# A change to a kernel

A Trainium2 kernel in raw Bass. Each change is traced through the code before it is run; then its result is given, and at the end why.

## The inputs

From the reference program:

~~~python
D_MODEL = 1024
BATCH = 1
SEQ = 256
DEPTH = 1
CHUNK = 64
N_MIXERS = 3
PLE_DIM = 256
D_FF = 4 * D_MODEL
NORM_EPS = 1e-6
SSM_GROUP = 16
SSM_GROUPS = D_MODEL // SSM_GROUP
SSM_STATE = 64
DT_MIN = 1e-3
DT_MAX = 1e-1
CONV_WIDTH = 3
FOX_HEAD_DIM = 64
FOX_HEADS = D_MODEL // FOX_HEAD_DIM
Q_BLOCK = 128
N_SSM_LAYERS = len(range(0, DEPTH, N_MIXERS))
N_CONV_LAYERS = len(range(1, DEPTH, N_MIXERS))
N_FOX_LAYERS = len(range(2, DEPTH, N_MIXERS))
DEPTH_2 = 2
GRID_W = 64
CTX_LEN = 256
HEAD_DIM = 64
BRANCH_WIDTH = D_MODEL // 2
FOURIER_GROUP_DIM = 64
FOURIER_GROUPS = BRANCH_WIDTH // FOURIER_GROUP_DIM
CONV_WIDTH_2 = BRANCH_WIDTH
CONV_KERNEL = 31
GQA_Q_HEADS = BRANCH_WIDTH // HEAD_DIM
GQA_GROUP = 4
GQA_KV_HEADS = GQA_Q_HEADS // GQA_GROUP
DIFF_QK_DIM = HEAD_DIM
DIFF_V_DIM = 2 * HEAD_DIM
DIFF_HEADS = BRANCH_WIDTH // DIFF_V_DIM
N_BRANCH = 4
FFN_HIDDEN = -(-8 * D_MODEL // (3 * 256)) * 256
ROPE_BASE = 10000.0
AXIS_ROT_DIM = HEAD_DIM // 2
EPS = 1e-6
def setup_inputs(seed=0):
    out = dict(first_inputs(seed))
    for name, value in second_inputs(seed + 1).items():
        if name != "x":
            out[name + "_2"] = value
    return out
def setup_inputs(seed=0):
    import zlib
    import numpy as np
    out = dict(_drawn_inputs(seed))
    spreads = {}
    factors = {'norm_ple': 8.0,
     'ssm_lam_re': 8.0,
     'ssm_lam_im': 2.874,
     'ssm_log_dt': 2.889,
     'ssm_b_re': 3.976,
     'ssm_b_im': 3.963,
     'ssm_c_re': 4.088,
     'ssm_c_im': 3.996,
     'norm_mix_2': 8.0,
     'conv_b_2': 8.0,
     'conv_ln_g_2': 8.0,
     'conv_ln_b_2': 8.0,
     'q_norm_2': 8.0,
     'k_norm_2': 8.0,
     'lam_q1_2': 4.267,
     'lam_k1_2': 3.067,
     'lam_q2_2': 3.862,
     'lam_k2_2': 5.504,
     'diff_norm_2': 8.0,
     'norm_ffn_2': 6.947,
     'final_norm_2': 2.908}
    for name, (base, spread) in spreads.items():
        noise = np.random.default_rng([zlib.crc32(name.encode()), seed]).standard_normal(out[name].shape)
        drawn = base * np.exp(spread * noise) if base else spread * noise
        out[name] = __import__('jax').numpy.asarray(drawn.astype(out[name].dtype))
    for name, factor in factors.items():
        out[name] = (out[name] * factor).astype(out[name].dtype)
    return out
~~~

## The kernel

This version passes the check below. Parts that the changes do not touch are left out, as marked.

~~~python
from contextlib import ExitStack
import numpy as np
import concourse.bass as bass
from concourse import mybir
F32 = mybir.dt.float32
F32R = mybir.dt.float32r
I32 = mybir.dt.int32
ALU = mybir.AluOpType
ACT = mybir.ActivationFunctionType
AX_X = mybir.AxisListType.X
P = 128
D = 1024
KD = D // P
SEQ = 256
CTX = 256
EPS = 1e-6
LN_EPS = 1e-5
FF1 = 4096
GROUPS, GH, STATE = 64, 16, 64
CH = 8
NCH = SEQ // CH
PAIRS = GROUPS // 2
# ... lines 23 to 31 left out
C_ID, C_DFT, C_DIM, C_ROPE, C_EYE, C_SEL, C_END = 0, 128, 640, 896, 1024, 1040, 1072
C_REP, C_CHK, C_ALL = 1072, 1200, 1216
REP, CHK = 128, 256
# ... lines 35 to 61 left out
        self.eng, self.sem, self.n = eng, sem, 0
    def add(self, ins):
        ins.then_inc(self.sem, 1)
        self.n += 1
        return ins
    def value(self):
        return self.n
    def wait(self):
        self.eng.wait_ge(self.sem, self.value())
# ... lines 71 to 75 left out
def build(nc, A, out, spill):
    ctx = ExitStack()
    with ctx:
# ... lines 79 to 91 left out
        def sem(name):
            return ctx.enter_context(nc.semaphore(name))
        const = sb("const", [P, C_END])
        ones = sb("ones", [P, P])
# ... lines 96 to 100 left out
        x, x_at, _ = at("x", [P, KD, SEQ + CTX])
# ... lines 102 to 109 left out
        ident = const[:, C_ID:C_ID + P]
        gb = ctx.enter_context(nc.psum_tensor("gb", [P, 4, 512], F32))
        mb = ctx.enter_context(nc.psum_tensor("mb", [P, 4, 512], F32))
        def area(start, limit):
            o = [start]
            def take(name, shape, dt=F32):
                t, _, e = at(name, shape, dt, offset=o[0])
# ... lines 117 to 122 left out
        xnat = part_a("xnat", [P, 2, D])
        vnat = at("vnat", [P, 4, P], F32, offset=arena0 + 32768)[0]
        cnat = part_a("cnat", [P, 2, 4, P])
        lnat = part_a("lnat", [PAIRS, 4, P])
        part_b = area(arena0, arena0 + 32768)
        F = part_b("F", [P, 2, 8, 2, CH, GH])
        V = part_b("V", [P, NCH, 2, PAIRS])
        w1 = part_b("w1", [P, 4, 2, P])
# ... lines 131 to 136 left out
        sq = part_c("sq", [P, D])
        tE = sq
        gnat = part_c("gnat", [GROUPS, GH])
        grep = part_c("grep", [GROUPS, CH, GH])
        ss = part_c("ss", [P, 4, 2])
        chk = part_c("chk", [P, 2, GH])
        fac = part_c("fac", [P, GROUPS + NCH])
        sine = part_c("sine", [P, 1])
        part_w = area(arena0 + 32768 + 16384, arena0 + 65536)
        Bb = part_w("Bb", [P, 2, PAIRS, GH])
# ... lines 147 to 150 left out
        E = part_d("E", [P, PAIRS, 2, CH, GH])
        toep_at = part_d.mark[0]
        toep = part_d("toep", [P, CH, GROUPS, GH])
        Fg = [F[:, 0], F[:, 1], F2, E[:, 24:32]]
        h32 = at("h32", [NCH, CH, D], F32, offset=arena1)[0]
# ... lines 156 to 158 left out
        S = part_d("S", [P, NCH, 2, PAIRS])
# ... lines 160 to 230 left out
        fhl = part_h("fhl", [P, FH, SEQ + CTX], F32R)
        s_const = sem("identity_loaded")
        s_small = sem("selectors_loaded")
        s_tab = sem("tables_loaded")
        s_pw = sem("powers_ready")
# ... lines 236 to 242 stand in the diff
        s_vt = sem("vectors_transposed")
        s_ct5 = sem("c_transposed")
        s_vc = sem("vectors_copied")
        s_Ctc = sem("c_copied")
        s_lc = sem("lambda_copied")
        s_th = sem("silu_tanh_ready")
        s_gr = sem("mixer_gain_spread")
        s_chk = sem("rstd_by_chunk_ready")
        s_fp5 = sem("factors_multiplied")
        s_fac = sem("factors_copied")
        s_F0 = sem("F_row_zero_copied")
        s_h32 = [sem(f"x_by_chunk_loaded{j}") for j in range(CH // 2)]
# ... lines 255 to 263 left out
        s_act = sem("act_step")
        s_dve = sem("dve_step")
        s_pool = sem("pool_step")
        s_ones = sem("ones_set")
        s_xt = sem("x_transposed")
# ... lines 269 to 277 left out
        s_ss = sem("squares_summed")
        s_U = sem("U_transposed")
# ... lines 280 to 313 left out
        s_x1 = sem("residual_added")
# ... lines 315 to 356 left out
        s_mx = sem("mixed_pair_complete")
        s_mh = sem("mixed_hi")
        s_ml = sem("mixed_lo")
        s_ft = sem("ffn_tanh")
# ... lines 361 to 367 stand in the diff
        s_Bb = sem("b_scaled")
        s_mod = sem("modulation_ready")
        s_res = sem("residual_complete")
        s_squ = sem("square_summed")
# ... lines 372 to 379 left out
        glu = A["ssm_w_glu"][0]
        m1, m2 = A["mlp_w1"][0], A["mlp_w2"][0]
        plw, plg = A["ple_w"][0], A["ple_gate_w"][0]
        wada = A["w_ada_2"]
# ... lines 384 to 387 left out
        p_glu = phase("glu", 8, 4, lambda it, j: cols(glu, it * 512 + (j // 2) * 256 + (0 if j % 2 else D)),
# ... lines 389 to 397 left out
        for l in range(LAYERS):
            win, wf = A["w_in_2"][l], [A[n][l] for n in ("w_four_2", "w_conv_2", "w_gqa_2", "w_diff_2")]
            f1, f3, f2, wo = A["w_ffn1_2"][l], A["w_ffn3_2"][l], A["w_ffn2_2"][l], A["w_out_2"][l]
# ... lines 401 to 404 left out
            def branch(b, l=l, win=win, wf=wf, q=q):
                q["b", b] = phase(f"branch{b}{l}", 8, 4,
                                  lambda it, j: cols(wf[b], it * 512 + (j // 2) * 256) if j % 2 else
                                  cols(win, it * 512 + (COL["gate"] + b * D + (j // 2) * 256)),
# ... lines 409 to 485 left out
        def load(sp, g):
            if g >= RING:
                last = RINGSEQ[g - RING]
                if last[0] == "ada":
                    sp.wait_ge(ada_used, last[1] + 1)
                else:
                    sp.wait_ge(w_ready, 2 * (last[1].m0 + last[2] + 1))
            now = RINGSEQ[g]
            if now[0] == "ada":
                l, b = divmod(now[1], ADA)
                sp.dma_start(rawv(g % RING, KD), cols(wada[l], b * 256)).then_inc(landed[g % RING], 16)
            else:
# ... lines 498 to 503 left out
                sp.dma_start(rawv(g % RING, p.kts[j], p.cols), p.src(it, j)).then_inc(landed[g % RING], 16)
        def toep_dma(sp):
            sp.wait_ge(s_T0, 1)
            sp.wait_ge(s_Kc, 2)
            for j in range(CH - 1):
                low = GH * (CH - 1 - j)
                sp.dma_start(toep[low:P, j, :, :], toep[0:P - low, CH - 1, :, :]).then_inc(s_T, 16)
# ... lines 511 to 519 left out
        ada_acc = [gb[:, 3, 0:256], mb[:, 2, 0:256], mb[:, 3, 0:256], mb[:, 2, 0:256]]
        ada_out = [gb[:, 3, 256:320], mb[:, 2, 256:320], mb[:, 3, 256:320], mb[:, 2, 320:384]]
        def ada_block(pe, n):
            i, (n0, n1) = next((i, g) for i, g in enumerate(GROUPS_ADA) if g[0] <= n < g[1])
# ... lines 524 to 532 left out
        def ada_copy(act, i):
            act.wait_ge(ada_used, GROUPS_ADA[i][1])
            act.wait_ge(s_at, i)
            nc.scalar.copy(adat[:, :], ada_acc[i]).then_inc(s_ac, 1)
        def ada_select(pe, i):
            pe.wait_ge(s_ac, i + 1)
            for b in range(2):
                ins = nc.tensor.matmul(ada_out[i][:, 32 * b:32 * b + 32], adat[:, b * P:b * P + P],
                                       const[:, C_SEL:C_END], start=True, stop=True)
# ... lines 542 to 544 left out
        def _(sp):
            sp.dma_start(const[:, 0:C_DFT], A["consts"][:, 0:C_DFT]).then_inc(s_const, 16)
            vec = [(0, "b_ada_2", 96), (96, "norm_mix", 8), (104, "norm_ffn", 8), (112, "norm_ple", 8),
                   (120, "norm_final", 8)]
            vec3 = [("norm_mix_2", 16), ("norm_ffn_2", 16), ("final_norm_2", 8), ("conv_b_2", 8),
                    ("conv_ln_g_2", 8), ("conv_ln_b_2", 8), ("c_2", 8), ("c_ctx_2", 8), ("diff_norm_2", 2)]
            def rows(name):
                a = A[name]
                if len(a.shape) == 2:
                    a = a.rearrange("l n -> (l n)")
# ... lines 555 to 560 stand in the diff
            nd = 0
            for r, n, k in vec:
                sp.dma_start(vnat[r:r + k, 0, :], rows(n)).then_inc(s_vnat, 16)
                nd += 1
            for l in range(LAYERS):
                sp.dma_start(vnat[0:TAPS * 4, 1 + l, :],
                             A["conv_w_2"][l].rearrange("k (t p) -> (k t) p", p=P)).then_inc(s_vnat, 16)
                nd += 1
            r = 0
            for n, k in vec3:
                sp.dma_start(vnat[r:r + k, 3, :], rows(n)).then_inc(s_vnat, 16)
# ... lines 572 to 574 left out
            for g in range(len(RINGSEQ)):
                if g == TABLES_AT:
                    sp.wait_ge(s_fp5, 1)
                    sp.dma_start(const[:, C_DFT:C_EYE], A["consts"][:, C_DFT:C_EYE]).then_inc(s_tab, 16)
                if g == TOEP_AT:
                    toep_dma(sp)
                for l in range(LAYERS):
                    here = x[:, :, 0:layer_T(l)]
                    if g == L2[l]["zf"].g[1]:
                        sp.wait_ge(s_xf, l + 1)
                        sp.dma_start(spill[:, :, 0:layer_T(l)], here).then_inc(s_xs, 16)
                    if g == L2[l]["b", 3].g[6]:
                        sp.wait_ge(s_xs, 16 * (l + 1))
                        sp.wait_ge(s_ott, l + 1)
                        sp.dma_start(here, spill[:, :, 0:layer_T(l)]).then_inc(s_xd, 16)
                load(sp, g)
            sp.wait_ge(s_out, 16 * 2)
        def unit_view(p, j, T):
            return gb[:, 2 * unit(p, j)[0], 0:T]
        def tview(p, j, nt):
            b = 2 * unit(p, j)[0]
            return gb[:, b:b + 2, :].rearrange("p b (t n) -> p (b t) n", n=256)[:, 0:nt, :]
# ... lines 597 to 612 left out
        def split_hi(act, g, h):
# ... lines 614 to 618 left out
            nc.scalar.copy(split_half(wh, p, j, h), raw_half(p, it, j, h)).then_inc(hi_ready, 1)
# ... lines 620 to 629 left out
        def gemm_act(act, p, evac, before=None, tail=None, split_first=True):
# ... lines 631 to 663 left out
        NORMS = [(1, SEQ, True), (1, SEQ, True)]
# ... lines 665 to 670 left out
        SIX = {n: i + 1 for i, n in enumerate((0, 1, 2, 4, 5, 7, 8))}
        LAST = {0: 1, 1: 2, 2: 3, 4: 4, 5: 6, 7: 7, 8: 9}
        def squares_act(act, n, ring):
            T = SEQ if n == 2 else NORMS[n][1]
            act.wait_ge(s_sp, SIX[n])
            if n in (5, 8):
                act.wait_ge(s_xr, LAST[n] - 1)
                nc.scalar.activation(ring[:, 0, 0:T], x[:, 6, 0:T], ACT.Square)
                act.wait_ge(s_xr, LAST[n])
                nc.scalar.activation(ring[:, 1, 0:T], x[:, 7, 0:T], ACT.Square).then_inc(s_sq, 1)
            else:
                act.wait_ge(s_xr, LAST[n])
                nc.scalar.activation(ring[:, 0:2, 0:T], x[:, 6:8, 0:T], ACT.Square).then_inc(s_sq, 1)
        def norm_act(act, n, src, ring, ready=None):
            kt, T, _ = NORMS[n]
            for k in range(kt):
# ... lines 687 to 689 left out
                nc.scalar.activation(ring[:, k % 4, 0:T], src(k), ACT.Square).then_inc(s_sq, 1)
        def first_norm_pe(pe, late):
            pe.wait_ge(s_sp, SIX[2])
            for t in range(2):
                ts = slice(t * P, t * P + P)
                for i in range(2):
                    nc.tensor.matmul(mb[:, t, 0:1], sqr[:, 2 + i, ts], ones[:, 0:1], start=(i == 0), stop=False)
                nc.tensor.matmul(mb[:, t, 1:2], wsq[:, ts], ones[:, 0:1], start=False, stop=False)
# ... lines 698 to 704 left out
            for t in range(2):
                for i in range(2):
                    nc.tensor.matmul(mb[:, t, 2:3], cxsq[:, 2 + i, t * P:t * P + P], ones[:, 0:1],
                                     start=(i == 0), stop=False)
                for i in range(4):
                    sq = (sqr[:, i, SEQ:SEQ + CTX] if i < 2 else cxsq2[:, i - 2, :])[:, t * P:t * P + P]
# ... lines 711 to 716 stand in the diff
            ins.then_inc(s_rb, 1)
            pe.wait_ge(s_dg1, 1)
# ... lines 719 to 728 stand in the diff
                pe.wait_ge(s_sp, SIX[n])
                for t in range(T // P):
                    for i in range(2):
                        nc.tensor.matmul(mb[:, t, 0:1], ring[:, 2 + i, t * P:t * P + P], ones[:, 0:1],
                                         start=(i == 0), stop=False)
                pe.wait_ge(s_sq, sq0[n] + 1)
                for t in range(T // P):
                    for i in range(2):
                        ins = nc.tensor.matmul(mb[:, t, 0:1], ring[:, i, t * P:t * P + P], ones[:, 0:1],
                                               start=False, stop=(i == 1))
                ins.then_inc(s_squ, 1)
            for k in range(kt if kt > 1 else 0):
                pe.wait_ge(s_sq, sq0[n] + k + 1)
                for t in range(T // P):
                    ins = nc.tensor.matmul(mb[:, t, 0:1], ring[:, k % 4, t * P:t * P + P], ones[:, 0:1],
                                           start=(k == 0), stop=(k == kt - 1))
                ins.then_inc(s_squ, 1)
        def norm_spread_pe(pe, n, dg):
            T = NORMS[n][1]
            pe.wait_ge(s_dg, n + 1)
            for t in range(T // P):
                ins = nc.tensor.matmul(mb[:, 0, t * P:t * P + P], dg[:, t, :], ident, start=True, stop=True)
            ins.then_inc(s_rb, 1)
        def rsqrt(T1, ms, y, t, ib, total, scale, eps, wide=None):
            def step(ins):
                T1.add(ins)
                T1.wait()
            v = nc.vector
            if total is not None:
                step(v.tensor_scalar(ms, total, scale, eps, ALU.mult, ALU.add))
            step(v.tensor_scalar(ib.bitcast(I32), ms.bitcast(I32), 1, None, ALU.arith_shift_right))
            step(v.tensor_scalar(y.bitcast(I32), ib.bitcast(I32), -1.0, 1597463007.0, ALU.mult, ALU.add))
            for i in range(3):
                step(v.tensor_tensor(t, y, y, ALU.mult))
                step(v.scalar_tensor_tensor(t, t, -0.5, ms, ALU.mult, ALU.mult))
                if i == 2 and wide is not None:
                    t, y = (a.unsqueeze(2).to_broadcast([P, a.shape[1], P]) for a in (t, y))
                    T1.add(v.scalar_tensor_tensor(wide, t, 1.5, y, ALU.add, ALU.mult))
                    return
                step(v.scalar_tensor_tensor(y, t, 1.5, y, ALU.add, ALU.mult))
# ... lines 769 to 788 left out
        def rms_head_dve(dve, T1, n, dg, count, eps):
            kt, T, _ = NORMS[n]
# ... lines 791 to 798 left out
            dve.sem_inc(s_dg, 1)
        def first_rms_dve(dve, T1):
# ... lines 801 to 818 left out
            dve.sem_inc(s_dg, 1)
            T1.add(v.tensor_tensor(dg1[:, 0:2, :], wide, y[:, :, 0:1].to_broadcast([P, 2, P]), ALU.mult))
            T1.wait()
            dve.sem_inc(s_dg1, 1)
# ... lines 823 to 833 left out
        def squares(T1, ring, f, nf, ts, more=None):
            if f >= 6:
                T1.wait()
                T1.eng.sem_inc(s_xr, 1)
# ... lines 838 to 855 left out
        def operand_act(act, n, ring, shift=None):
            _, T, _ = NORMS[n]
            for k in range(KD):
                act.wait_ge(s_xn, op0[n] - KD + k + 1)
                if shift is None:
                    nc.scalar.copy(xh[:, k, 0:T], ring[:, k % 4, 0:T]).then_inc(s_xh, 1)
# ... lines 862 to 866 left out
        def norm_dve(dve, T1, n, gain, ring, dg, in_place=False, shift=None):
            _, T, _ = NORMS[n]
# ... lines 869 to 901 left out
        ITEMS = []
# ... lines 903 to 942 left out
        def exponential(act, n, c):
# ... lines 944 to 946 left out
            nc.scalar.activation(probs[:, c % PROBS, 0:nk(n)], gb[:, c % 4, 0:nk(n)], ACT.Exp,
                                 bias=mx[:, 0, c % 8:c % 8 + 1], scale=1.0,
                                 accum_out=mx[:, 1, c % 8:c % 8 + 1]).then_inc(s_ex, 1)
# ... lines 950 to 973 left out
        def grouped_pe(pe, l):
# ... lines 975 to 989 left out
            for i in range(len(mine) + LAG + 1):
                if i < len(mine):
                    _, _, t, h, keys, c0 = ITEMS[mine[i][0]]
# ... lines 993 to 1005 left out
        def grouped_act(act, l):
            mine = pairs(l)
            def copies(n, e):
# ... lines 1009 to 1012 left out
                nc.scalar.copy(gprobt[:, (2 * g + e) % 4, 0:nk(n)], mb[:, n % 2, 0:nk(n)]).then_inc(s_tc, 1)
            for i in range(len(mine) + LAG + 1):
# ... lines 1015 to 1020 left out
                if i >= LAG + 1:
                    n0 = mine[i - LAG - 1][0]
                    _, _, t, h, _, _ = ITEMS[n0]
                    g = pair_index(n0)
                    act.wait_ge(s_go, g + 1)
                    nc.scalar.copy(brh[:, h // 2, t * P:t * P + P], mb[:, 2 + g % 2, 0:P]).then_inc(s_gh, 1)
        def grouped_dve(dve, D1, l):
            mine = pairs(l)
            v = nc.vector
            for i in range(len(mine) + LAG + 2):
# ... lines 1031 to 1035 left out
                if i >= LAG + 2:
                    n0 = mine[i - LAG - 2][0]
                    _, _, t, h, _, _ = ITEMS[n0]
# ... lines 1039 to 1050 left out
        def diff_pe(pe, l):
# ... lines 1052 to 1063 left out
            for i in range(len(mine) + 3):
                if i < len(mine):
                    _, _, t, h, keys, c0 = ITEMS[mine[i]]
# ... lines 1067 to 1081 left out
        def diff_act(act, l):
            mine = items(l, "d")
            for i in range(len(mine) + 3):
# ... lines 1085 to 1089 left out
                if 2 <= i < len(mine) + 2:
# ... lines 1091 to 1094 left out
                    nc.scalar.copy(probt[:, n % 2, 0:nk(n)], mb[:, n % 2, 0:nk(n)]).then_inc(s_tc, 1)
                if i >= 3:
                    n = mine[i - 3]
                    _, _, t, h, _, _ = ITEMS[n]
                    act.wait_ge(s_om, diff_index(n) + 1)
                    nc.scalar.copy(dq[:, t, h * P:h * P + P], mb[:, 2 + n % 2, 0:P]).then_inc(s_on, 1)
# ... lines 1101 to 1124 left out
        def heads_act(act, l, name, nt, more=None, ahead_of=None):
            p = L2[l][name]
            def evac(it, j):
# ... lines 1128 to 1145 left out
                elif name == "zf":
                    nc.scalar.copy(dst[:, 0:nt:2], src[:, 0:nt:2]).then_inc(s_zc, 1)
# ... lines 1148 to 1263 left out
        def branch4(pe, l, b, before=None):
# ... lines 1265 to 1297 left out
        def transposes_pe(pe, l, kind, i0, i1):
            if i0 == 0:
                pe.wait_ge(s_qn, 2 * l + (1 if kind == "g" else 2))
            for i in range(i0, i1):
                src, hi, lo, w, ntk, _ = tlist(l, kind)[i]
# ... lines 1303 to 1349 left out
        def layer_act(act, l):
# ... lines 1351 to 1354 left out
            if l == 0:
                for k, name in enumerate(("q_norm_2", "k_norm_2")):
                    act.dma_start(qkg[:, :, k, :], A[name].partition_broadcast(P)).then_inc(s_qkg, 16)
                for k, name in enumerate(("lam_q1_2", "lam_k1_2", "lam_q2_2", "lam_k2_2")):
                    act.dma_start(lamv[:, k, :].rearrange("p (l n) -> p l n", l=LAYERS),
                                  A[name].partition_broadcast(P)).then_inc(s_qkg, 16)
            gemm_act(act, q["cv"], pair_tanh(act, q["cv"], T, th2))
            if l == 0:
                act.wait_ge(s_lm, 1)
                nc.scalar.activation(st[:, 0, 4:8], st[:, 0, 0:4], ACT.Exp).then_inc(s_le, 1)
# ... lines 1365 to 1368 left out
            def dft_hi(s_):
# ... lines 1370 to 1372 left out
                for f in range(4):
                    nc.scalar.copy(brh[:, f, s_ * SEQ:(s_ + 1) * SEQ], mb[:, f, 0:SEQ]).then_inc(s_brh, 1)
# ... lines 1375 to 1458 left out
        def modulation_part(dve, D1, i):
# ... lines 1460 to 1468 left out
            dve.sem_inc(s_mod, 1)
# ... lines 1470 to 1479 left out
        def lambda_sums(dve, D1):
# ... lines 1481 to 1488 left out
            dve.sem_inc(s_lm, 1)
# ... lines 1490 to 1499 left out
        def layer_dve(dve, D1, l):
# ... lines 1501 to 1522 left out
            dve.sem_inc(s_xf, 1)
# ... lines 1524 to 1643 left out
            def beside_0(pair):
# ... lines 1645 to 1650 left out
                if pair == 2:
                    D1.wait()
                    dve.sem_inc(s_qn, 1)
# ... lines 1654 to 1690 left out
            dve.sem_inc(s_cy, 1)
# ... lines 1692 to 1705 left out
            dve.sem_inc(s_qn, 1)
# ... lines 1707 to 1718 left out
            dve.sem_inc(s_qv, 1)
# ... lines 1720 to 1726 left out
            def merge_heads():
# ... lines 1728 to 1744 left out
                dve.sem_inc(s_oh, 1)
# ... lines 1746 to 1775 left out
            for half in range(2):
                for i in range(1 + half):
                    p, f0 = q["f1", half, i], ffn_pair0(l, half, i)
                    t0 = 4 * 2 * i if half else 0
                    for it in range(p.n // p.body):
                        for j in range(0, p.body, 2):
# ... lines 1782 to 1789 left out
                            dve.sem_inc(drained[unit(p, j + 1)[0]], 1)
                            dve.sem_inc(s_fp, 1)
# ... lines 1792 to 1798 left out
            dve.sem_inc(s_res, 1)
# ... lines 1800 to 1803 left out
                dve.wait_ge(s_brh, n + f + 1)
                nc.vector.scalar_tensor_tensor(dqTl[:, f, 0:T], mb[:, f, 0:T], dgain[:, l:l + 1],
                                               dqTh[:, f, 0:T].bitcast(F32), ALU.mult, ALU.subtract)\
                    .then_inc(s_brl, 1)
# ... lines 1808 to 1821 stand in the diff
            A1.add(nc.scalar.activation(sm[:, 3, :], sm[:, 2, :], ACT.Exp))
            A1.wait()
# ... lines 1824 to 1838 stand in the diff
                    A1.wait()
# ... lines 1840 to 1870 stand in the diff
            act.wait_ge(s_vc, 1)
            act.wait_ge(s_vz, 2)
            A1.add(nc.scalar.activation(sc[:, :, 30:31], vecs[:, V_C:V_C + 8].rearrange("p (k o) -> p k o", o=1),
                                        ACT.Tanh, scale=0.5))
            A1.add(nc.scalar.activation(sc[:, :, 31:32], vecs[:, V_CC:V_CC + 8].rearrange("p (k o) -> p k o", o=1),
                                        ACT.Tanh, scale=0.5))
            A1.wait()
            act.sem_inc(s_th, 1)
            def v_copy(r):
                act.wait_ge(s_w1u, 8 * (r + 1))
                nc.scalar.copy(V[:, :, :, 8 * r:8 * r + 8].rearrange("p c r q -> p q r c"),
                               mb[:, r, :].rearrange("p (q r c) -> p q r c", r=2, c=NCH)).then_inc(s_Vc, 1)
            f_row_zero(2)
            f_row_zero(3)
            for q in range(PAIRS):
# ... lines 1886 to 1888 left out
                nc.scalar.copy(w1[:, q % 4, :, :], gb[:, 1 + q % 2, 0:256].rearrange("p (r m) -> p r m", r=2))\
# ... lines 1890 to 1893 left out
            for i, banks in enumerate((gb[:, 1:3, :], mb[:, 2:4, :])):
                act.wait_ge(s_KT, i + 1)
                nc.scalar.copy(KT[:, 2 * i:2 * i + 2, :, :], banks.rearrange("p b (r n) -> p r b n", r=2))\
                    .then_inc(s_KTc, 1)
            act.wait_ge(s_K, 1)
            lags = toep[:, CH - 1, :, :].rearrange("p (q b) h -> p b q h", b=2)
            for b in range(2):
                nc.scalar.copy(lags[:, b, :, :], mb[:, b, :].rearrange("p (q h) -> p q h", h=GH)).then_inc(s_Kc, 1)
            def gelu_square(d):
                act.wait_ge(s_yv, d + 1)
                nc.scalar.activation(gl[:, d % 2, 1, :], gl[:, d % 2, 0, :], ACT.Square).then_inc(s_y2, 1)
# ... lines 1905 to 1924 left out
            act.dma_start(pnat[:, :, :], A["p"][0, 0].rearrange("(a p) d -> p a d", p=P)).then_inc(s_p, 16)
            operand_act(act, 0, sqr)
            def relu(it, j):
# ... lines 1928 to 1931 left out
                nc.scalar.copy(hidh[:, slice(it * 8 + 2 * j, it * 8 + 2 * j + 2), :], two(pr, j % 2, SEQ)).then_inc(s_rq, 1)
# ... lines 1933 to 1936 left out
            nc.scalar.copy(pth[:, :, :], gb[:, 3, :].rearrange("p (k t) -> p k t", k=2)).then_inc(s_ph, 1)
            act.dma_start(cxnat[:, :, :], A["ctx_2"][0].rearrange("(a p) d -> p a d", p=P)).then_inc(s_cx, 16)
            operand_act(act, 1, sqr)
            def context_copy(it, j):
# ... lines 1941 to 1943 left out
                if 4 * it + j in (5, 7):
                    act.wait_ge(s_cxt, i + 1)
                    nc.scalar.copy(x[:, 4 * i:4 * i + 4, SEQ:SEQ + CTX],
                                   mb[:, 0:2, :].rearrange("p b (k t) -> p (b k) t", k=2)).then_inc(s_cxc, 1)
                if 4 * it + j == 7:
                    act.wait_ge(s_cxc, 2)
                    for i, dst in enumerate((sqr[:, 0:2, SEQ:SEQ + CTX], cxsq2[:, :, :])):
                        nc.scalar.activation(dst, x[:, 4 + 2 * i:6 + 2 * i, SEQ:SEQ + CTX], ACT.Square)\
# ... lines 1952 to 1957 left out
            for a in range(2):
                act.wait_ge(s_ot, a + 1)
                nc.scalar.copy(onat[:, a, :], mb[:, 2 * a:2 * a + 2, :].rearrange("p b n -> p (b n)")).then_inc(s_oc, 1)
# ... lines 1961 to 1963 left out
        def _(pool):
            nc.gpsimd.memset(vnat[:, :, :], 0.0).then_inc(s_vz, 1)
            nc.gpsimd.memset(ones[:, :], 1.0).then_inc(s_ones, 1)
            nc.gpsimd.memset(sc[:, :, :], 0.0).then_inc(s_vz, 1)
            nc.gpsimd.memset(Ct[:, :, :, GH:], 0.0).then_inc(s_vz, 1)
            pool.wait_ge(s_lnat, 16 * 3)
            for ri, name in enumerate(("ssm_b_re", "ssm_b_im")):
# ... lines 1971 to 1981 stand in the diff
            def pstep(ins):
                P1.add(ins)
                P1.wait()
            g_ = nc.gpsimd
            pool.wait_ge(s_pw, 1)
            pstep(g_.tensor_copy(aP[:, 1, :, :], pw[:, CH, :, :]))
            for n, lo in ((1, 2), (2, 3), (4, 5)):
                k = lo - 1 if n == 1 else n
                br, bi = (aP[:, k, ri, :].unsqueeze(1).to_broadcast([P, n, PAIRS]) for ri in range(2))
# ... lines 1991 to 1999 left out
            pool.sem_inc(s_aP, 1)
            pool.wait_ge(s_U, 1)
            nc.gpsimd.memset(toep[:, 0:CH - 1, :, :], 0.0).then_inc(s_T0, 1)
# ... lines 2003 to 2007 left out
            pool.sem_inc(s_sc, 1)
            pool.wait_ge(s_S, 1)
            for p in phases:
                if p is L2[0]["cv"]:
# ... lines 2012 to 2023 left out
                    pool.sem_inc(s_cq, 1)
# ... lines 2025 to 2092 left out
        def _(pe):
            pe.wait_ge(s_const, 16)
            pe.wait_ge(s_ones, 1)
            pe.wait_ge(s_lnat, 16 * 3)
            for a in range(2):
                nc.tensor.transpose(mb[:, 1, 32 * a:32 * a + 32], lnat[:, a, :], ident[0:PAIRS, 0:PAIRS])
            pe.wait_ge(s_ldt, 1)
            nc.tensor.transpose(mb[:, 1, 64:96], lnat[:, 2, :], ident[0:PAIRS, 0:PAIRS]).then_inc(s_lt, 1)
            pe.wait_ge(s_xnat, 16)
            for k in range(KD):
                for a in range(2):
# ... lines 2104 to 2121 stand in the diff
            pe.wait_ge(s_chk, 1)
            for a in range(2):
                c = 256 + GROUPS + GH * a
                ins = nc.tensor.matmul(gb[:, 0, c:c + GH], const[:, REP:CHK], chk[:, a, :], start=True, stop=True)
            ins.then_inc(s_fp5, 1)
            pe.wait_ge(s_vnat, 16 * NVEC)
            for a in range(4):
                ins = nc.tensor.transpose(gb[:, 1, a * P:a * P + P], vnat[:, a, :], ident)
            ins.then_inc(s_vt, 1)
            pe.wait_ge(s_small, 32)
            pe.wait_ge(s_vc, 1)
            def w1_transposes(q):
                if q % 8 == 0:
                    pe.wait_ge(s_F, q // 8 + 1)
                    pe.wait_ge(s_F0, 2 * (q // 8 + 1))
                if q >= 2:
                    pe.wait_ge(s_w1, q - 1)
                for ri in range(2):
                    ins = nc.tensor.transpose(gb[:, 1 + q % 2, ri * P:ri * P + P],
                                              Fg[q // 8][:, q % 8, ri, :, :], ident)
                ins.then_inc(s_w1t, 1)
            lo_, hi_ = slice(0, 64), slice(64, 128)
            def v_products(q):
                pe.wait_ge(s_w1, q + 1)
                for ri in range(2):
                    for g in range(2):
                        c = (q % 8) * 64 + ri * 32
                        ins = nc.tensor.matmul(mb[64 * g:64 * g + 64, q // 8, c:c + NCH],
                                               w1[:, q % 4, ri, 64 * g:64 * g + 64], U[:, 2 * q + g, :],
# ... lines 2151 to 2200 left out
            pe.wait_ge(s_T, 16 * (CH - 1))
# ... lines 2202 to 2289 left out
        def _(dve):
# ... lines 2291 to 2302 left out
            dve.wait_ge(s_lnat, 16 * 3)
            v.tensor_copy(lnat[:, 2, :].rearrange("p (g s) -> p g s", g=2),
                          lnat[:, 3, 0:2].unsqueeze(2).to_broadcast([PAIRS, 2, STATE])).then_inc(s_ldt, 1)
# ... lines 2306 to 2321 left out
            dve.sem_inc(s_ang, 1)
# ... lines 2323 to 2329 left out
            def powers(t):
                for n, lo in ((1, 2), (2, 3), (4, 5)):
                    k = lo - 1 if n == 1 else n
                    fac_ = [t[:, k, ri, :].unsqueeze(1).to_broadcast([P, n, PAIRS]) for ri in range(2)]
# ... lines 2334 to 2336 left out
            dve.sem_inc(s_pw, 1)
# ... lines 2338 to 2343 left out
            D1.add(v.tensor_tensor(sm[:, 17, :], ni, lr, ALU.mult))
            D1.add(v.tensor_tensor(sm[:, 18, :], sm[:, 12, :], li, ALU.mult))
            step(v.tensor_tensor(sm[:, 13, :], sm[:, 13, :], sm[:, 14, :], ALU.add))
            D1.add(v.reciprocal(sm[:, 19, :], sm[:, 13, :]))
            D1.add(v.tensor_tensor(sm[:, 15, :], sm[:, 15, :], sm[:, 16, :], ALU.add))
# ... lines 2349 to 2361 stand in the diff
                 tE[:, 0:PAIRS * GH].rearrange("p (q h) -> p q h", h=GH))
            dve.sem_inc(s_Bb, 1)
            def outer(dst, j0, r, low, op0, op1):
                q = slice(8 * r, 8 * r + 8)
                pj = [pw[:, j0:j0 + CH, ri, q][:, 0:dst[0].shape[2]].rearrange("p j q -> p q j").unsqueeze(3)
                      .to_broadcast([P, 8, dst[0].shape[2], GH]) for ri in range(2)]
                lw = [low[:, ri, q, 0:GH].unsqueeze(2).to_broadcast([P, 8, dst[0].shape[2], GH]) for ri in range(2)]
                tmp = tE[:, 0:8 * dst[0].shape[2] * GH].rearrange("p (q j h) -> p q j h", q=8, h=GH)
                for ri, op in ((0, op0), (1, op1)):
                    D1.add(v.tensor_tensor(dst[ri], pj[0], lw[ri], ALU.mult))
                    step(v.tensor_tensor(tmp, pj[1], lw[1 - ri], ALU.mult))
                    step(v.tensor_tensor(dst[ri], dst[ri], tmp, op))
# ... lines 2374 to 2379 stand in the diff
                outer([Fg[r][:, :, ri, 1:CH, :] for ri in range(2)], 1, r, Bb, ALU.subtract, ALU.add)
                dve.sem_inc(s_F, 1)
            def e_group(r):
                if r == 1:
                    dve.wait_ge(s_K, 1)
                if r == 3:
# ... lines 2386 to 2392 stand in the diff
            step(v.tensor_tensor(Ug, mb[:, :, :].rearrange("p b (g c) -> p (b g) c", c=NCH),
                                 fac[:, 0:GROUPS].unsqueeze(2).to_broadcast([P, GROUPS, NCH]), ALU.mult))
            step(v.tensor_tensor(Ug, Ug, fac[:, GROUPS:GROUPS + NCH].unsqueeze(1).to_broadcast([P, GROUPS, NCH]),
                                 ALU.mult))
            dve.sem_inc(s_Uc, 1)
# ... lines 2398 to 2402 left out
            dve.wait_ge(s_small, 32)
            dve.wait_ge(s_Db, 16)
            v.tensor_tensor(Db, Db, const[0:GH, C_EYE:C_SEL].unsqueeze(1).unsqueeze(1)
                            .to_broadcast([GH, 4, 16, GH]), ALU.mult).then_inc(s_sk, 1)
            D1.add(v.memset(S[:, 0, :, :], 0.0))
            dve.wait_ge(s_aP, 1)
            for i, n in enumerate((1, CH)):
# ... lines 2410 to 2415 left out
            def advance(nxt, cur, add, i, n):
                t = tS[:, 0:n, :, :]
                ar = aP[:, (1, CH)[i], 0, :].unsqueeze(1).unsqueeze(1).to_broadcast([P, n, 2, PAIRS])
                ai = aS[:, i, :, :].unsqueeze(1).to_broadcast([P, n, 2, PAIRS])
# ... lines 2420 to 2454 left out
            dve.sem_inc(s_S, 1)
# ... lines 2456 to 2484 left out
            def gated_residual(p, T, more=None):
# ... lines 2486 to 2503 left out
                dve.sem_inc(s_res, 1)
# ... lines 2505 to 2530 left out
            dve.sem_inc(s_res, 1)
# ... lines 2532 to 2542 left out
            dve.sem_inc(s_res, 1)
# ... lines 2544 to 2549 left out
def kernel(**inputs):
# ... lines 2551 to 2553 left out
    arrays, A = {}, {}
    for name in _INS + ["consts"]:
        a = np.ascontiguousarray(shape_constants() if name == "consts" else inputs[name])
        arrays[f"in_{name}"] = a
        A[name] = nc.dram_tensor(f"in_{name}", a.shape, mybir.dt.from_np(a.dtype), kind="ExternalInput").ap()
# ... lines 2559 to 2563 left out
~~~

## The check

Each version is built for the chip and then run in the instruction-level simulator with its race detector on. The run must end, and the outputs must be finite and agree with the reference within bounds. A version can fail by a data race, a semaphore race, a deadlock, NaN or inf, wrong values, a read of memory that it has not written, or a refusal by the build. The simulator fills memory that was never written with NaN and refuses most reads of bytes that still belong to an earlier tile.

## Change 1, to the kernel above

~~~diff
--- before.py
+++ after.py
@@ -236,7 +236,7 @@
         s_aP = sem("chunk_powers_ready")
         s_lnat = sem("lambda_loaded")
         s_vnat = sem("vectors_loaded")
-        s_gn = sem("mixer_gain_loaded")
+        s_gn = sem("mixer_gain_and_imaginary_c_loaded")
         s_Db = sem("skip_gain_loaded")
         s_Bn = sem("b_loaded")
         s_lt = sem("lambda_transposed")
@@ -361,7 +361,7 @@
         s_fp = sem("ffn_product")
         s_fh = sem("ffn_hi")
         s_fl = sem("ffn_lo")
-        s_cnat = sem("c_loaded")
+        s_cnat = sem("real_c_loaded")
         s_xnat = sem("x_loaded")
         s_vz = sem("vectors_cleared")
         s_ldt = sem("log_dt_spread")
@@ -555,6 +555,15 @@
                 return a.rearrange("(r p) -> r p", p=P)
             sp.dma_start(lnat[:, 0, :], A["ssm_lam_re"][0].rearrange("(q g) p -> q (g p)", g=2)).then_inc(s_lnat, 16)
             sp.wait_ge(s_lnat, 16 * 3)
+            xc = A["x"][0].rearrange("(c j) d -> j c d", j=CH)
+            sp.dma_start(xnat[:, :, :], A["x"][0].rearrange("(a p) d -> p a d", p=P)).then_inc(s_xnat, 16)
+            for j in range(CH):
+                sp.dma_start(h32[:, CH - 1 - j, :], xc[j]).then_inc(s_h32[j // 2], 16)
+            c_im = A["ssm_c_im"][0].rearrange("(r q g) h p -> r g q h p", r=4, g=2)
+            for r in range(4):
+                for g in range(2):
+                    sp.dma_start(cnat[:, 1, r, 64 * g:64 * g + 64], c_im[r, g]).then_inc(s_gn, 16)
+            sp.dma_start(gnat[:, :], A["norm_mix"][0].rearrange("(g h) -> g h", h=GH)).then_inc(s_gn, 16)
             sp.dma_start(const[:, C_EYE:C_END], A["consts"][:, C_EYE:C_END]).then_inc(s_small, 16)
             sp.dma_start(const[:, REP:CHK + GH], A["consts"][:, C_REP:C_ALL]).then_inc(s_small, 16)
             sp.wait_ge(s_vz, 1)
@@ -711,6 +720,7 @@
                     ins = nc.tensor.matmul(mb[:, t, 2:3], sq, ones[:, 0:1], start=False, stop=(i == 3))
             ins.then_inc(s_squ, 1)
             late()
+            unused_products(5)
             pe.wait_ge(s_dg, 3)
             for t in range(4):
                 ins = nc.tensor.matmul(mb[:, 0, t * P:t * P + P], ones[:, :], dg2[:, t, :], start=True, stop=True)
@@ -719,10 +729,17 @@
             for t in range(2):
                 ins = nc.tensor.matmul(mb[:, 1, t * P:t * P + P], ones[:, :], dg1[:, t, :], start=True, stop=True)
             ins.then_inc(s_rb1, 1)
+            unused_products(2)
+        def unused_products(n):
+            for _ in range(n):
+                nc.tensor.matmul(gb[:, 2, 0:2 * P], ones[:, :], ones[:, :].unsqueeze(1).to_broadcast([P, 2, P]),
+                                 start=True, stop=True)
         def norm_pe(pe, n, ring, dg, late=lambda: None):
             norm_sums_pe(pe, n, ring)
             late()
+            unused_products(5 if n > 1 else 1)
             norm_spread_pe(pe, n, dg)
+            unused_products(3)
         def norm_sums_pe(pe, n, ring):
             kt, T, _ = NORMS[n]
             if kt == 1:
@@ -1808,14 +1825,10 @@
         @block.scalar
         def _(act):
             A1 = Tally(act, s_act)
-            xc = A["x"][0].rearrange("(c j) d -> j c d", j=CH)
             act.dma_start(lnat[:, 3, 0:2], A["ssm_log_dt"][0].rearrange("(q g) -> q g", g=2)).then_inc(s_lnat, 16)
             act.dma_start(lnat[:, 1, :], A["ssm_lam_im"][0].rearrange("(q g) p -> q (g p)", g=2)).then_inc(s_lnat, 16)
-            act.wait_ge(s_lnat, 16 * 3)
-            act.dma_start(gnat[:, :], A["norm_mix"][0].rearrange("(g h) -> g h", h=GH)).then_inc(s_gn, 16)
-            act.dma_start(xnat[:, :, :], A["x"][0].rearrange("(a p) d -> p a d", p=P)).then_inc(s_xnat, 16)
-            for j in range(CH):
-                act.dma_start(h32[:, CH - 1 - j, :], xc[j]).then_inc(s_h32[j // 2], 16)
+            act.wait_ge(s_ones, 1)
+            A1.add(nc.scalar.activation(sine[:, :], ones[:, 0:1], ACT.Exp))
             act.wait_ge(s_lt, 1)
             nc.scalar.copy(sm[:, 0:3, :], mb[:, 1, 0:96].rearrange("p (a q) -> p a q", a=3)).then_inc(s_lc, 1)
             act.wait_ge(s_lc, 1)
@@ -1824,15 +1837,13 @@
             act.sem_inc(s_dt, 1)
             act.wait_ge(s_mag, 1)
             A1.add(nc.scalar.activation(sm[:, 6, :], sm[:, 4, :], ACT.Exp))
-            act.wait_ge(s_const, 16)
-            A1.add(nc.scalar.activation(sine[:, :], ident[:, 0:1], ACT.Sin))
+            A1.wait()
+            A1.add(nc.scalar.activation(sine[:, :], ones[:, 0:1], ACT.Sin))
             act.wait_ge(s_ang, 1)
             A1.add(nc.scalar.activation(sm[:, 7, :], sm[:, 5, :], ACT.Sin))
             A1.add(nc.scalar.activation(sm[:, 8, :], sm[:, 5, :], ACT.Sin, scale=0.5))
             A1.wait()
             act.sem_inc(s_sin, 1)
-            act.wait_ge(s_gn, 16)
-            nc.scalar.copy(grep[:, :, :], gnat[:, :].unsqueeze(1).to_broadcast([GROUPS, CH, GH])).then_inc(s_gr, 1)
             act.wait_ge(s_xnat, 16)
             for a in range(2):
                 if a:
@@ -1840,31 +1851,32 @@
                 A1.add(nc.scalar.activation(sq[:, :], xnat[:, a, :], ACT.Square, accum_out=ss[:, 0, a:a + 1]))
             A1.wait()
             act.sem_inc(s_ss, 1)
+            act.wait_ge(s_xt, 1)
+            nc.scalar.copy(x[:, :, 0:SEQ], gb[:, :, :].rearrange("p b (k t) -> p (b k) t", k=2)).then_inc(s_x1, 1)
             for j in range(CH):
                 if j % 2 == 0:
                     act.wait_ge(s_h32[j // 2], 32)
                 nc.scalar.copy(xg[:, :, CH - 1 - j, :], h32[:, CH - 1 - j, :].rearrange("p (g h) -> p g h", h=GH))\
                     .then_inc(s_xg, 1)
-                if j == 3:
+            def f_row_zero(r):
+                act.wait_ge(s_Bb, 1)
+                if r < 2:
                     act.wait_ge(s_xt, 1)
-                    nc.scalar.copy(x[:, :, 0:SEQ], gb[:, :, :].rearrange("p b (k t) -> p (b k) t", k=2))\
-                        .then_inc(s_x1, 1)
+                if r == 1:
+                    act.wait_ge(s_ct5, 1)
+                if r == 3:
+                    act.wait_ge(s_U, 1)
+                for ri in range(2):
+                    nc.scalar.copy(Fg[r][:, :, ri, 0, :], Bb[:, ri, 8 * r:8 * r + 8, :]).then_inc(s_F0, 1)
+            act.wait_ge(s_gn, 16 * 9)
+            nc.scalar.copy(grep[:, :, :], gnat[:, :].unsqueeze(1).to_broadcast([GROUPS, CH, GH])).then_inc(s_gr, 1)
+            f_row_zero(0)
             act.wait_ge(s_ct5, 1)
             act.wait_ge(s_vz, 3)
             nc.scalar.copy(Ct[:, 0, :, 0:GH], gb[:, 2, :].rearrange("p (q h) -> p q h", h=GH)).then_inc(s_Ctc, 1)
             nc.scalar.mul(Ct[:, 1, :, 0:GH], gb[:, 3, :].rearrange("p (q h) -> p q h", h=GH), -1.0).then_inc(s_Ctc, 1)
             act.wait_ge(s_fp5, 1)
             nc.scalar.copy(fac[:, :], gb[:, 0, 256:256 + GROUPS + NCH]).then_inc(s_fac, 1)
-            def f_row_zero(r):
-                act.wait_ge(s_Bb, 1)
-                if r < 2:
-                    act.wait_ge(s_xt, 1)
-                    act.wait_ge(s_ct5, 1)
-                if r == 3:
-                    act.wait_ge(s_U, 1)
-                for ri in range(2):
-                    nc.scalar.copy(Fg[r][:, :, ri, 0, :], Bb[:, ri, 8 * r:8 * r + 8, :]).then_inc(s_F0, 1)
-            f_row_zero(0)
             f_row_zero(1)
             act.wait_ge(s_vt, 1)
             nc.scalar.copy(vecs[:, :], gb[:, 1, 0:480]).then_inc(s_vc, 1)
@@ -1971,11 +1983,10 @@
                 bn = A[name][0].rearrange("(q g) p h -> (g p) q h", g=2)
                 for r in range(2):
                     pool.dma_start(Bn[:, ri, 16 * r:16 * r + 16, :], bn[:, 16 * r:16 * r + 16, :]).then_inc(s_Bn, 16)
-            for ri, name in enumerate(("ssm_c_re", "ssm_c_im")):
-                c5 = A[name][0].rearrange("(r q g) h p -> r g q h p", r=4, g=2)
-                for r in range(4):
-                    for g in range(2):
-                        pool.dma_start(cnat[:, ri, r, 64 * g:64 * g + 64], c5[r, g]).then_inc(s_cnat, 16)
+            c_re = A["ssm_c_re"][0].rearrange("(r q g) h p -> r g q h p", r=4, g=2)
+            for r in range(4):
+                for g in range(2):
+                    pool.dma_start(cnat[:, 0, r, 64 * g:64 * g + 64], c_re[r, g]).then_inc(s_cnat, 16)
             pool.dma_start(Db, A["ssm_d"][0].rearrange("(k g h) -> k g h", k=4, h=GH)
                            .partition_broadcast(GH)).then_inc(s_Db, 16)
             P1 = Tally(pool, s_pool)
@@ -2104,18 +2115,19 @@
                     ins = nc.tensor.transpose(gb[:, k // 2, (k % 2) * 256 + a * P:(k % 2) * 256 + a * P + P],
                                               xnat[:, a, k * P:k * P + P], ident)
             ins.then_inc(s_xt, 1)
+            pe.wait_ge(s_x1, 1)
+            pe.wait_ge(s_cnat, 16 * 8)
+            pe.wait_ge(s_gn, 16 * 9)
+            for ri in range(2):
+                for r in range(4):
+                    ins = nc.tensor.transpose(gb[:, 2 + ri, r * P:r * P + P], cnat[:, ri, r, :], ident)
+            ins.then_inc(s_ct5, 1)
             pe.wait_ge(s_lc, 1)
             pe.wait_ge(s_xg, CH)
             for g in range(GROUPS):
                 ins = nc.tensor.transpose(mb[:, g // 16, (g % 16) * NCH:(g % 16) * NCH + NCH],
                                           xg[:, g, :, :], ident[0:NCH, 0:NCH])
             ins.then_inc(s_U, 1)
-            pe.wait_ge(s_x1, 1)
-            pe.wait_ge(s_cnat, 16 * 16)
-            for ri in range(2):
-                for r in range(4):
-                    ins = nc.tensor.transpose(gb[:, 2 + ri, r * P:r * P + P], cnat[:, ri, r, :], ident)
-            ins.then_inc(s_ct5, 1)
             pe.wait_ge(s_gr, 1)
             pe.wait_ge(s_small, 32)
             nc.tensor.matmul(gb[:, 0, 256:256 + GROUPS], grep[:, :, :], ident[0:GROUPS, 0:GROUPS], start=True, stop=True)
@@ -2349,13 +2361,6 @@
             step(v.tensor_tensor(sm[:, 17, :], sm[:, 17, :], sm[:, 18, :], ALU.subtract))
             D1.add(v.tensor_tensor(sm[:, 15, :], sm[:, 15, :], sm[:, 19, :], ALU.mult))
             step(v.tensor_tensor(sm[:, 17, :], sm[:, 17, :], sm[:, 19, :], ALU.mult))
-            dve.wait_ge(s_ss, 1)
-            rsqrt(D1, ss[:, 1, :], ss[:, 2, :], ss[:, 3, :], ss[:, 0, :], ss[:, 0, :], 1.0 / D, EPS)
-            dve.wait_ge(s_small, 32)
-            for a in range(2):
-                D1.add(v.tensor_scalar(chk[:, a, :], const[:, CHK:CHK + GH], ss[:, 2, a:a + 1], None, ALU.mult))
-            D1.wait()
-            dve.sem_inc(s_chk, 1)
             dve.wait_ge(s_Bn, 16 * 4)
             cf = [sm[:, k, :].unsqueeze(2).to_broadcast([P, PAIRS, GH]) for k in (15, 17)]
             cmul(Bb[:, 0, :, :], Bb[:, 1, :, :], Bn[:, 0, :, :], Bn[:, 1, :, :], cf[0], cf[1],
@@ -2374,6 +2379,7 @@
             def f_group(r):
                 if r == 0:
                     dve.wait_ge(s_xt, 1)
+                if r == 1:
                     dve.wait_ge(s_ct5, 1)
                 if r == 2:
                     dve.wait_ge(s_vt, 1)
@@ -2386,7 +2392,14 @@
                     dve.wait_ge(s_w1t, PAIRS)
                 outer([E[:, 8 * r:8 * r + 8, ri, :, :] for ri in range(2)], 1, r, Ct, ALU.add, ALU.subtract)
                 dve.sem_inc(s_E, 1)
+            dve.wait_ge(s_ss, 1)
             f_group(0)
+            rsqrt(D1, ss[:, 1, :], ss[:, 2, :], ss[:, 3, :], ss[:, 0, :], ss[:, 0, :], 1.0 / D, EPS)
+            dve.wait_ge(s_small, 32)
+            for a in range(2):
+                D1.add(v.tensor_scalar(chk[:, a, :], const[:, CHK:CHK + GH], ss[:, 2, a:a + 1], None, ALU.mult))
+            D1.wait()
+            dve.sem_inc(s_chk, 1)
             dve.wait_ge(s_U, 1)
             dve.wait_ge(s_fac, 1)
             Ug = U[:, :, :]
~~~

### Trace

1. The hunks in order.
 - Names: `s_gn` and `s_cnat` get new labels only.
 - SP queue: after `sp.wait_ge(s_lnat, 16 * 3)` come `xnat`, eight `h32` loads, eight imaginary `cnat` loads on `s_gn`, then `gnat` on `s_gn`.
 - `unused_products`: PE products into `gb[:, 2, 0:256]`, called 5 and 2 times in `first_norm_pe`, and 5 or 1 then 3 times in `norm_pe`.
 - ACT start: DMAs removed, an Exp into `sine` added, and the Sin warm-up reads `ones` after an added `A1.wait()`.
 - ACT middle: the `grep` copy moves after the `xg` loop, the `x` copy before it; `f_row_zero(0)` moves earlier, with `s_ct5` only for r == 1.
 - Pool: only the real half of `cnat` remains.
 - PE: the `cnat` transposes move ahead of the `U` transposes.
 - DVE: the `s_ss` wait, rsqrt and `chk` block leaves the place before `Bb`; `s_ss` is waited for before `f_group(0)`, and the rest follows it. `f_group` waits for `s_ct5` only at r == 1.

2. Semaphore counts. `s_gn` receives 4 * 2 = 8 DMAs of `c_im` plus one of `gnat`, 9 * 16 = 144. Both waits ask for `16 * 9`, the full total, so no partial set can satisfy them. `s_cnat` receives 8 * 16 = 128 from the pool and PE waits for `16 * 8`. `s_h32[j // 2]` still gets two DMAs, 32, the value waited for. `s_xnat` gets 16.

3. Do the new DMAs read or write under the right names? `c_im[r, g]` uses the removed loop's rearrangement, with destination `cnat[:, 1, r, 64 * g:64 * g + 64]`, shape [128, 64] seen as q, h by p. `xc` is now defined in the SP body, where it is used. Pool writes `cnat[:, 0, ...]`, so the halves are disjoint. PE waits for both semaphores before transposing.

4. `sine`: `act.wait_ge(s_ones, 1)` covers the read of `ones`. The Exp and later Sin both write `sine[:, :]`, with `A1.wait()` between. The removed `act.wait_ge(s_const, 16)` guarded `ident`, which ACT no longer reads there.

5. PSUM at the start. The x transposes fill `gb` banks 0 to 3. ACT copies them out under `s_xt` and increments `s_x1`. PE then has `pe.wait_ge(s_x1, 1)` ahead of the `cnat` transposes into `gb` banks 2 and 3, so those are ordered. The `U` transposes into `mb` keep `pe.wait_ge(s_lc, 1)`, which covers ACT's read of `mb[:, 1, 0:96]`.

6. Does the reorder deadlock? PE reaches `s_ct5` after `s_x1`, which ACT gives before the `xg` loop. `s_gr` follows that loop, needing only `s_gn`. ACT then stops in `f_row_zero(0)` on `s_Bb`; DVE gives `s_Bb` without anything from later ACT code. DVE takes `s_ss`, does `f_group(0)`, and gives `s_chk`; PE gives `s_fp5`; ACT gives `s_fac`; DVE goes on. No cycle shows.

7. Is `F[:, 0]` safe without `s_ct5`? `F` is 16384 bytes per partition, 8192 per half, and `xnat` is also 8192. With `xnat` first in `part_a`, `F[:, 0]` matches it and `cnat` falls under `F[:, 1]`; the start of `part_a` is in omitted lines. For `xnat`, the readers are PE (`s_xt`) and ACT's Square (`s_ss`, waited for before `f_group(0)`). On ACT, the row-zero copy follows the squares' own `A1.wait()`. The r == 1 case retains `s_ct5` on both engines.

8. `unused_products`. `ones` is fp32 [128, 128]; the moving operand is [128, 2, 128], 256 columns, and the output is 256 fp32, 1 KiB of one bank, start and stop both set. In `norm_sums_pe` the preceding `s_sq` wait follows squares of the finished last x rows, which follow DVE's reads of the product units. The first norm ends its sums with work on mixed operands, and `late` is left out, so what it leaves in bank 2 is not visible. Nothing printed conflicts.

9. Now the removed DVE block and the wait that went with it: `dve.wait_ge(s_ss, 1)`. Formerly it stood before
 `cmul(Bb[:, 0, :, :], Bb[:, 1, :, :], ... , tE[:, 0:PAIRS * GH]...)`.
 What did it protect besides `ss`? The allocation says `sq = part_c("sq", [P, D])` and `tE = sq`. So the cmul's scratch is the first 32 * 16 = 512 fp32 elements of `sq`, 2048 bytes on each partition.
 ACT writes all 1024 columns of the same buffer, twice:
 `nc.scalar.activation(sq[:, :], xnat[:, a, :], ACT.Square, accum_out=ss[:, 0, a:a + 1])`, for a = 0 and a = 1, then `A1.wait()` and `act.sem_inc(s_ss, 1)`.
 In the new order DVE meets only `dve.wait_ge(s_Bn, 16 * 4)` before the cmul, and `dve.wait_ge(s_ss, 1)` after it, before `f_group(0)`.

10. Could another chain order them? `s_Bn` is raised by pool DMAs and says nothing of ACT. ACT's last printed signal before the squares is `act.sem_inc(s_sin, 1)`, given before `act.wait_ge(s_xnat, 16)`; DVE's use of the sines can rest on that, but it does not cover the squares. In the other direction ACT does not wait for `s_Bb` until `f_row_zero(0)`, after both squares. `s_xt` comes from PE's reading of `xnat`, not from ACT, and DVE takes it only inside `f_group`. Some DVE lines between the sines and the coefficients are left out, but the printed code has no signal between the second Square and `s_ss` that they could use. The Trainium skill's overview calls engines independent, joined only by semaphores, and unsynchronised access to the same memory a hazard.

11. Consequence. With `xnat` now queued on SP behind `s_lnat`, the squares can run while DVE computes coefficients and then the `Bb` products. Both engines write the same SBUF bytes, and DVE reads its scratch back. A Square landing between DVE's product and its add would also put x squared into `Bb`. The accumulated `ss` is unaffected, since nothing printed reads `sq` itself as squares. Whatever the timing, the two write sets are unordered, which the race detector reports first.

12. Weighing. Counts, loads, bank handover and the wait graph close. The unordered use of `sq` under its second name `tE` does not. The forecast is a data race between ACT's Square into `sq` and DVE's cmul scratch for `Bb`; possible wrong values rank behind it.

Verdict before the run: it fails with a data race (chance of passing: 6 in 100).

### Result

The version failed with a data race.

~~~text
RaceCondition: Single-core race (core 0)
WRITE(sq_74) without proper synchronization with prior op WRITE(sq_74) which is Activation instruction #11, but this WRITE is only synchronized with Activation instructions through #9.
Prior Instruction I-783 : ACT Activation wait:S[act_step]>=7 out=[dt.float32@sq_74_set:[[1024, 128], [1, 1024]], dt.float32@ss_77_set+1:[[8, 128], [1, 1]]] in=[dt.float32@xnat_62_set+1024:[[2048, 128], [1, 1024]], 0, 1, 0] func=ActivationFunctionType.Square  update:S[act_step]++1
Current Instruction I-18605 : DVE TensorTensor out=[dt.float32@sq_74_set:[[1024, 128], [1, 512]]] in=[dt.float32@Bn_91_set+512:[[1024, 128], [1, 512]], dt.float32@sm_69_set+544:[[768, 128], [1, 32], [0, 16]]] op=AluOpType.mult  update:S[dve_step]++1
~~~

## Trying a fix

Step 9 found this fault: I-783, the Square with source offset 1024 and so a = 1, and I-18605, the 512-column cmul write through tE, meet on sq_74. The message's ACT #11 lies beyond #9. Moving the s_ss wait before cmul supplies the order; rsqrt and chk stay late.

~~~diff
--- before.py
+++ after.py
@@ -2362,4 +2362,5 @@
             D1.add(v.tensor_tensor(sm[:, 15, :], sm[:, 15, :], sm[:, 19, :], ALU.mult))
             step(v.tensor_tensor(sm[:, 17, :], sm[:, 17, :], sm[:, 19, :], ALU.mult))
+            dve.wait_ge(s_ss, 1)
             dve.wait_ge(s_Bn, 16 * 4)
             cf = [sm[:, k, :].unsqueeze(2).to_broadcast([P, PAIRS, GH]) for k in (15, 17)]
@@ -2393,5 +2394,4 @@
                 outer([E[:, 8 * r:8 * r + 8, ri, :, :] for ri in range(2)], 1, r, Ct, ALU.add, ALU.subtract)
                 dve.sem_inc(s_E, 1)
-            dve.wait_ge(s_ss, 1)
             f_group(0)
             rsqrt(D1, ss[:, 1, :], ss[:, 2, :], ss[:, 3, :], ss[:, 0, :], ss[:, 0, :], 1.0 / D, EPS)
~~~

`s_ss` is raised after both Squares have completed, so every write through `tE` in the cmul and in `f_group` follows them. ACT reaches that signal without `s_Bb`, so the earlier wait adds no cycle, and no count or buffer changes. The remaining risk is a fault hidden behind the first: the `unused_products` writes into `gb` bank 2 after the omitted `late` work, or an overlap set by omitted offsets. A pass is more likely than not. Chance of passing: 86 in 100.

The patched version passed the check.

The run confirms that waiting for `s_ss` before `cmul` removes the reported race, and no other fault shows; the patched version was not run on a chip. The patch cures the fault. It takes back only the position of that wait and gives up the overlap of the `Bb` products with the Squares. Another place to mend is the scratch argument `tE` of the `cmul`, given room that the Squares do not write.

## Why change 1 failed

The deciding rule is from the Trainium skill's overview: engines join only through semaphores. Before the change, `dve.wait_ge(s_ss, 1)` stood ahead of the `cmul`; it looked like a guard for `ss` only, but also ordered the scratch after the Squares. A chip could be harmed (not run): a Square landing between product and add corrupts `Bb`.

The trace in hindsight. The forecast was right, and steps 9 and 10 decided it. One sentence of step 10 is too strong: each Square is added through `A1.add` and so raises `s_act`, a signal before `s_ss`. No printed DVE line waits for it that far, so the step's conclusion stands. The message settles that step's doubt about the left-out DVE lines: they do not carry the order as far as the second Square. Step 7 rested on the unprinted start of `part_a`, and step 8 on an unprinted `late` and product units; the patched version passed with those lines unchanged, which answers both for the simulator only. The trace named no second fault, and none showed.

To carry over. When a wait is moved later, list every buffer its signaller wrote or read before the signal, under every alias such as `tE = sq`, and check each access now lying before the wait, not just the data the wait seems named for.
